# A change to a kernel

A Trainium2 kernel in Tile for eight cores. Each change is traced through the code before it is run; then its result is given, and at the end why.

## The inputs

From the reference program:

~~~python
D_MODEL = 1024
BATCH = 1
SEQ = 256
DEPTH = 2
CTX_LEN = 256
GRID_W = 64
N_DIFF_HEADS = 4
DIFF_HEAD_DIM = 64
DIFF_V_DIM = 2 * DIFF_HEAD_DIM
DIFF_WIDTH = N_DIFF_HEADS * DIFF_V_DIM
ROPE_FREQS = DIFF_HEAD_DIM // 4
ROPE_THETA = 10000.0
Q_BLOCK = 128
POOL_WINDOWS = (2, 4, 8, 16)
N_POOL_GROUPS = len(POOL_WINDOWS)
POOL_GROUP_DIM = D_MODEL // 8
POOL_WIDTH = N_POOL_GROUPS * POOL_GROUP_DIM
MIX_WIDTH = DIFF_WIDTH + POOL_WIDTH
MIX_IN_WIDTH = 3 * DIFF_WIDTH + POOL_WIDTH
CONV_WIDTH = 31
CONV_CH = D_MODEL
D_FF = 2816
N_MOD = 9
N_EVEN = (DEPTH + 1) // 2
N_ODD = DEPTH // 2
ALPHA = (2.0 * DEPTH) ** 0.25
BETA = (8.0 * DEPTH) ** -0.25
FFN_HALF = 0.5
LN_EPS = 1e-5
kernel_name = 'hybrid_diffattn_pool_conformer_dit'
_first_inputs = setup_float32
~~~

The reference program's inputs, by name, type and shape, before any split over the cores:

~~~text
x: bfloat16 [1, 256, 1024]
c: bfloat16 [1, 1024]
ctx: bfloat16 [1, 256, 1024]
c_ctx: bfloat16 [1024]
w_ada: bfloat16 [2, 1024, 9216]
b_ada: bfloat16 [2, 9216]
ln_g: bfloat16 [2, 3, 1024]
ln_b: bfloat16 [2, 3, 1024]
w_ffn_in: bfloat16 [2, 2, 1024, 5632]
w_ffn_out: bfloat16 [2, 2, 2816, 1024]
w_mix_in: bfloat16 [1, 1024, 2048]
w_mix_out: bfloat16 [1, 1024, 1024]
lam_q1: bfloat16 [1, 64]
lam_k1: bfloat16 [1, 64]
lam_q2: bfloat16 [1, 64]
lam_k2: bfloat16 [1, 64]
subln_g: bfloat16 [1, 128]
w_pool: bfloat16 [1, 4, 128, 128]
pool_scale: bfloat16 [1, 512]
w_c1: bfloat16 [1, 1024, 2048]
b_c1: bfloat16 [1, 2048]
w_dw: bfloat16 [1, 31, 1024]
b_dw: bfloat16 [1, 1024]
conv_ln_g: bfloat16 [1, 1024]
conv_ln_b: bfloat16 [1, 1024]
w_c2: bfloat16 [1, 1024, 1024]
b_c2: bfloat16 [1, 1024]
~~~

## The kernel

This version passes the check below. Parts that the changes do not touch are left out, as marked.

~~~python
import math
from contextlib import ExitStack
import ml_dtypes
import numpy as np
import concourse.bass as bass
from concourse import mybir
F32 = mybir.dt.float32
I32 = mybir.dt.int32
BF = mybir.dt.bfloat16
ALU = mybir.AluOpType
AF = mybir.ActivationFunctionType
AX = mybir.AxisListType
G8 = [list(range(8))]
ALPHA = math.sqrt(2.0)
# ... lines 15 to 19 left out
def _rope_tables():
# ... lines 21 to 27 left out
    src = np.where(pair == 0, p + 16, p - 16)
    rot[src, p] = np.where(pair == 0, -1.0, 1.0)
    return np.cos(ang).astype(np.float32), np.sin(ang).astype(np.float32), rot
def _pool_bands():
    out = np.zeros((8, 2, 128, 128), np.float32)
    for r in range(8):
        win, half = (2, 4, 8, 16)[r % 4], r // 4
        for c in range(128):
            pos = half * 128 + c
            lo, hi = max(pos - win // 2, 0), min(pos - win // 2 + win, 256)
# ... lines 38 to 42 left out
def kernel(tc, ins, outs):
# ... lines 44 to 46 left out
    hd = pid % 4
# ... lines 48 to 51 left out
    ET = mybir.EngineType
    with ExitStack() as es:
        sb = es.enter_context(tc.sbuf_pool(name="sb", bufs=1))
        wk = es.enter_context(tc.sbuf_pool(name="wk", bufs=2))
        pm = es.enter_context(tc.psum_pool(name="pm", bufs=3))
        py = es.enter_context(tc.psum_pool(name="py", bufs=2))
        pz = es.enter_context(tc.psum_pool(name="pz", bufs=2))
        pst = es.enter_context(tc.psum_pool(name="pst", bufs=1))
        def T(shape, dt, name):
            return sb.tile(shape, dt, name=name)
        def PS(shape, dt=F32, name="mm"):
            return pm.tile(shape, dt, name=name, tag="mm")
# ... lines 64 to 66 left out
            return ap.unsqueeze(1).to_broadcast([ap.shape[0], k, ap.shape[1]])
        def mrg(ap):
            return ap.rearrange("p k c t -> p k (c t)")
        V, A, PE = nc.vector, nc.scalar, nc.tensor
# ... lines 71 to 78 stand in the diff
        convr = T([128, 8, 2, 16], BF, "convr")
# ... lines 80 to 88 stand in the diff
            return cc.sems[nsem[0] - 1]
        def allgather(dst, src, pat):
            s = sem()
            inc = cc.remote_dma_broadcast_einops(dst, src, remote_sem=s, repeat=pat)
            cc.wait_inc(s, inc, acquire=[dst])
        def alltoall(dst, src, pat):
            s = sem()
            inc = cc.remote_dma_broadcast_einops(dst, src, remote_sem=s, rearrange=pat)
# ... lines 97 to 100 left out
        stH = T([32, 128], BF, "stH")
        stA = T([128, 128], BF, "stA")
        stB = T([128, 128], BF, "stB")
        V.memset(stG[:], 0.0)
        V.memset(stH[:], 0.0)
        V.memset(stA[:], 0.0)
        V.memset(stB[:], 0.0)
        A.dma_start(out=mats[:], in_=c_mats[:])
        A.dma_start(out=stC[0:8, :], in_=ins["c"][:, :].rearrange("o (r f) -> (o r) f", f=128))
        A.dma_start(out=stC[8:16, :], in_=ins["c_ctx"][:].rearrange("(r f) -> r f", f=128))
        A.preload_act_table(AF.Silu)
        adA = wk.tile([128, 8, 1152], BF, name="adA", tag="ada", bufs=1)
        ad0, ad1a, ad1b = adA[:, :, 0:256], adA[:, :, 256:640], adA[:, :, 640:1152]
# ... lines 114 to 116 left out
        def ada_src(l, off, n):
            return ada[l].rearrange("(k p) n -> p k n", p=128)[:, :, bass.ds(pid * n + off, n)]
        def dma(out, in_, after=None):
            d = nc.sync.dma_start(out=out, in_=in_)
            if after is not None:
                tc.add_manual_dep(d.ins, after.ins.name,
                                  mybir.DependencyInfo(mybir.DependencyClass.Sync, mybir.DependencyReason.DATA),
                                  reason="release this group of loads")
            return d
# ... lines 126 to 129 left out
        def ba_rows(st, r, l, off, n):
            dma(st[r:r + n, :], ba[l, bass.ds(pid * n * 128 + off, n * 128)].rearrange("(r f) -> r f", f=128))
        ba_rows(stG, 0, 0, 0, 2)
        ba_rows(stG, 2, 0, 2048, 3)
        class Ffn:
            def __init__(self, l, i):
                self.w1 = wk.tile([128, 8, 2, 352], BF, name="w1", tag="w1", bufs=3)
                self.w2 = wk.tile([128, 3, 1024], BF, name="w2", tag="w2", bufs=3)
                self.src = ins["w_ffn_in"][l, i].rearrange("(k p) (g n) -> p k g n", p=128, g=2)[:, :, :, bass.ds(pid * 352, 352)]
                self.so = ins["w_ffn_out"][l, i]
            def load1(self, kk, g, after=None):
                dma(self.w1[:, kk:kk + 4, g, :], self.src[:, kk:kk + 4, g, :], after)
            def load2(self, after=None):
                dma(self.w2[:, 0:2, :], self.so[0:256, :].rearrange("(j p) n -> p j n", p=128), after)
                dma(self.w2[0:96, 2, :], self.so[256:352, :])
            def load(self, after=None):
                for i, (kk, g) in enumerate(((0, 0), (4, 0), (0, 1), (4, 1))):
                    self.load1(kk, g, after if i == 0 else None)
                self.load2()
        W = [Ffn(0, 0)]
# ... lines 150 to 152 left out
        ident = mats[:, 0, :]
# ... lines 154 to 159 left out
        def warm(n):
            ps = pst.tile([128, 512], F32, name="warm", tag="st")
            for _ in range(n):
                PE.matmul(ps[:], lhsT=junk[:, 0:128], rhs=junk[:], start=True, stop=True)
# ... lines 164 to 178 left out
        for dst, src in ((stA[18:66, :], ins["ln_g"][:].rearrange("l i (k f) -> (l i k) f", f=128)),
                         (stA[66:114, :], ins["ln_b"][:].rearrange("l i (k f) -> (l i k) f", f=128)),
                         (stA[114:122, :], ins["b_c2"][0].rearrange("(k f) -> k f", f=128)),
                         (stA[122:123, :], ins["subln_g"][:])):
            A.dma_start(out=dst, in_=src)
        def modvec(adw, ntile, bias, dst):
            ps = PS([128, ntile, 2])
            for t in range(ntile):
                for k in range(8):
                    PE.matmul(ps[:, t, :], lhsT=adw[:, k, t * 128:(t + 1) * 128], rhs=silc[:, :, k],
                              start=(k == 0), stop=(k == 7))
            loc = wk.tile([128, ntile, 2], F32, name="mloc", tag=f"mloc{ntile}", bufs=1)
            r = V.tensor_tensor(out=loc[:], in0=ps[:], in1=bc(bias, 2), op=ALU.add)
            allgather(dst[:].rearrange("p (r t) s -> p r t s", r=8), loc[:], "R p t s -> S p R t s")
            return r
        s0 = T([128, 8, 2], F32, "s0")
        def to_T(src, a, hi=None):
            ps = [pool.tile([128, 4, 128], BF, name="xT", tag=tag) for pool, tag in ((pm, "mm"), hi or (py, "y"))]
# ... lines 197 to 199 left out
        def mod_in(xt, s):
# ... lines 201 to 204 left out
            for k in range(4, 8):
                A.activation(hm[:, k, :], xt[1][:, k - 4, :], AF.Identity, bias=m0[:, k, s:s + 1], scale=s0[:, k, s:s + 1])
            return hm
        def own_resid(xt, name):
            h = T([128, 8, 16], F32, name)
            for i in range(2):
                V.tensor_scalar(out=h[:, 4 * i:4 * i + 4], in0=xt[i][:, :, bass.ds(pidv * 16, 16)], scalar1=ALPHA, scalar2=None, op0=ALU.mult)
            return h
        gt = T([128, 5, 8], F32, "gt")
        def gate(idx, src_ap, mul):
            V.tensor_scalar(out=gt[:, idx, :], in0=src_ap, scalar1=mul, scalar2=None, op0=ALU.mult)
            return gt[:, idx, :]
        class Chunk:
            def __init__(self, rhs, w, recv):
                self.rhs, self.w, self.recv = rhs, w, recv
            def g_mm(self, j, gu):
                m = 96 if j == 2 else 128
                if j == 0 and gu == 0:
                    self.a = wk.tile([128, 3, 128], BF, name="act", tag="act")
                    self.ps = {}
                if gu == 0:
                    self.ps[j] = PS([128, 2, 128])
                for k in range(8):
                    i = PE.matmul(self.ps[j][0:m, gu, :], lhsT=self.w.w1[:, k, gu, j * 128:j * 128 + m], rhs=self.rhs(k), start=(k == 0), stop=(k == 7))
                if (j, gu) == (1, 0):
# ... lines 230 to 240 stand in the diff
                self.silu(j)
                if mul:
                    self.mul(j)
            def mm2(self, js):
                if 0 in js:
                    self.ys = [py.tile([128, 4, 128], F32, name="y", tag="y") for _ in range(2)]
                for d in range(8):
                    for j in js:
                        m = 96 if j == 2 else 128
                        self.end = PE.matmul(self.ys[d // 4][:, d % 4, :], lhsT=self.w.w2[0:m, j, d * 128:(d + 1) * 128], rhs=self.a[0:m, j, :],
                                  start=(j == 0 and d % 4 == 0), stop=(j == 2), skip_group_check=True)
            def send(self):
                part = wk.tile([128, 8, 8, 16], BF, name="part", tag="part")
                for hh in range(2):
# ... lines 255 to 273 stand in the diff
                if g is None:
                    self.zb, self.z = None, y
                    self.zbap = y
                    A.activation(self.zq[:], y, AF.Square)
                    return
# ... lines 279 to 284 stand in the diff
                self.z, self.zbap = z[:], self.zb[:]
            def stats(self):
                n = self.n
                self.st = pst.tile([128, n], F32, name="st", tag="st")
                self.mu = wk.tile([128, 2, n], F32, name="mu", tag=f"mu{n}", bufs=4)
                for dst, src in ((self.mean, self.zbap), (self.st[:], self.zq[:])):
                    for k in range(8):
                        PE.matmul(dst, lhsT=ones[:], rhs=src[:, k], start=(k == 0), stop=(k == 7))
# ... lines 293 to 299 stand in the diff
                self.zc = wk.tile([128, 8, n], F32, name="zc", tag=f"zc{n}", bufs=4 if n == 16 else 1)
                self.zg = wk.tile([128, 8, n], F32, name="zg", tag=f"zg{n}", bufs=2 if n == 16 else 1)
                V.scalar_tensor_tensor(out=v, in0=st[:], scalar=EPS, in1=self.mu[:, 1, :], op0=ALU.add, op1=ALU.subtract)
                for i, _ in enumerate(rsqrt(self.rs, v, (q[:, 2, :], q[:, 3, :]))):
                    if i == 0:
# ... lines 305 to 323 stand in the diff
        def vec8():
            nv[0] += 1
            return T([128, 8], F32, f"v8_{nv[0]}")
        xt = [to_T(xs, 0)]
        psG = PS([128, 32], BF)
        PE.transpose(psG[:], stG[:], ident[0:32, 0:32])
        vG = T([128, 5], F32, "vG")
        V.tensor_copy(out=vG[:], in_=psG[:, 0:5])
        loc = modvec(ad0, 2, vG[:, 0:2], m0)
        xt.append(to_T(xs, 1))
        warm(5)
        W[0].load1(4, 1, loc)
        W[0].load2()
        for kk in range(0, 8, 4):
# ... lines 338 to 343 stand in the diff
        latA = Chunk(lambda k: hml[0][:, k, :], W[0], a2as[0])
        latB = Chunk(lambda k: hml[1][:, k, :], W[0], a2as[1])
        for gu in range(2):
            for j in range(3):
                latA.g_mm(j, gu)
        for j in range(3):
            latA.silu(j)
            latA.mul(j)
        latA.mm2((0, 1))
        latA.mm2((2,))
        latA.send()
        loc = modvec(ad1a, 3, vG[:, 2:5], m1a)
        for kk in range(0, 8, 4):
            dma(ad1b[:, kk:kk + 4, :], ada_src(0, 5120, 512)[:, kk:kk + 4], loc if kk == 0 else None)
# ... lines 358 to 367 stand in the diff
        lamv = T([128, 4, 64], BF, "lamv")
        wpl = T([128, 128], BF, "wpl")
        def mod_affine(li, shift, scale):
            g, b = vec8(), vec8()
            V.scalar_tensor_tensor(out=g[:], in0=scale, scalar=1.0, in1=lng[:, li * 8:li * 8 + 8], op0=ALU.add, op1=ALU.mult)
            V.scalar_tensor_tensor(out=b[:], in0=scale, scalar=1.0, in1=lnb[:, li * 8:li * 8 + 8], op0=ALU.add, op1=ALU.mult)
            V.tensor_tensor(out=b[:], in0=b[:], in1=shift, op=ALU.add)
            return g, b
        vA = T([128, 128], F32, "vA")
        vH = T([128, 13], F32, "vH")
        lng, lnb = vA[:, 18:66], vA[:, 66:114]
# ... lines 379 to 405 stand in the diff
            mv["g0c"] = gate(1, m1a[:, 0:8, 1], 0.5)
        def mod0b():
            psA = PS([128, 128], BF)
            PE.transpose(psA[:], stA[:], ident)
            V.tensor_copy(out=vA[:], in_=psA[:])
# ... lines 411 to 420 stand in the diff
        def flatten(ev, i):
            V.tensor_copy(out=flat[:, i].rearrange("p k (r t) -> p k r t", r=8), in_=ev[:].rearrange("p r k t -> p k r t"))
        def ctx_in(a, hi):
            t = to_T(cs, a, hi)
# ... lines 425 to 433 stand in the diff
        dma(band[:], c_band[bass.ds(pid, 1)].rearrange("o a p t -> p (o a) t"))
# ... lines 435 to 461 stand in the diff
            for i in range(2):
                V.scalar_tensor_tensor(out=lamt[:], in0=lamv[:, 2 * i, :], scalar=1.0, in1=lamv[:, 2 * i + 1, :], op0=ALU.mult, op1=ALU.mult,
                                       accum_out=lams[:, i:i + 1])
            lame = T([128, 2], F32, "lame")
            nlam = T([128, 1], F32, "nlam")
            A.activation(lame[:], lams[:], AF.Exp)
            V.scalar_tensor_tensor(out=nlam[:], in0=lame[:, 1:2], scalar=-LAM0, in1=lame[:, 0:1], op0=ALU.add, op1=ALU.subtract)
            return nlam
        def proj(out, g, ev):
            for k in range(8):
                i = PE.matmul(out, lhsT=wmi[:, k, g, :], rhs=ev[:, :, k, :], start=(k == 0), stop=(k == 7))
            return i
        qT = T([128, 128], BF, "qT")
        kT = T([128, 4, 128], BF, "kT")
# ... lines 476 to 497 stand in the diff
            for k in range(8):
                i = PE.matmul(pv[:], lhsT=flat[:, a, k, :], rhs=wmi[:, k, 2:4, :].rearrange("p g n -> p (g n)"),
                              start=(k == 0), stop=(k == 7))
            A.copy(out=vs[:, a, :], in_=pv[:, 0:128])
            A.copy(out=us[:, a, :], in_=pv[:, 128:256])
            return i
        def ctx_k(a):
            pk = PS([128, 128])
            i = proj(pk[:], 1, evs[a])
            A.copy(out=kT[:, a, :], in_=pk[:])
            return i
        def ctx_v(a):
            pv = PS([128, 128])
            for k in range(8):
# ... lines 512 to 562 stand in the diff
            PE.matmul(sc[m][:, lo:hi, :], lhsT=qT[m * 64:(m + 1) * 64, :], rhs=kT[m * 64:(m + 1) * 64, lo:hi, :], start=True, stop=True)
# ... lines 564 to 587 stand in the diff
        for m in range(2):
            ppt = PS([128, 4, 128], BF)
            for kt in range(4):
                PE.transpose(ppt[:, kt, :], pex[:, m, kt * 128:(kt + 1) * 128], ident)
            if m == 0:
                V.tensor_copy(out=pT[:, m], in_=ppt[:])
# ... lines 594 to 604 stand in the diff
        V.scalar_tensor_tensor(out=o1[:], in0=po[1][:], scalar=sm[:, 11:12], in1=o0[:], op0=ALU.mult, op1=ALU.add)
        rr = T([128, 4], F32, "rr")
        V.scalar_tensor_tensor(out=o0[:], in0=o1[:], scalar=1.0 / 128.0, in1=o1[:], op0=ALU.mult, op1=ALU.mult, accum_out=rr[:, 0:1])
        A.activation(rr[:, 1:2], rr[:, 0:1], AF.Ln, bias=epsT[:])
        A.activation(rr[:, 2:3], rr[:, 1:2], AF.Exp, scale=-0.5)
        A.preload_act_table(AF.Silu)
        on = T([128, 128], BF, "on")
        V.tensor_scalar(out=on[:], in0=o1[:], scalar1=rr[:, 2:3], scalar2=1.0 - LAM0, op0=ALU.mult, op1=ALU.mult)
        pot = PS([128, 128], BF)
        PE.transpose(pot[:], on[:], ident)
# ... lines 615 to 624 stand in the diff
                for k in range(8):
                    PE.matmul(ps[:, d, :], lhsT=w[:, k, d * 128:(d + 1) * 128], rhs=rhs(k), start=(k == 0), stop=(k == 7))
# ... lines 627 to 652 stand in the diff
        for g in range(2):
            dma(wc1[:, :, g, :], srcc[:, :, g, :])
# ... lines 655 to 667 stand in the diff
        nbg = T([128, 1], F32, "nbg")
        V.tensor_scalar(out=nbg[:], in0=vB[:, 57:58], scalar1=0.5, scalar2=None, op0=ALU.mult)
        zp = T([128, 288], BF, "zp")
# ... lines 671 to 713 stand in the diff
        ca = T([128, 8, 32], F32, "ca")
        ln.norm(vB[:, 0:8])
        ln.out(ca[:], vB[:, 8:16])
# ... lines 717 to 727 stand in the diff
            fsb = wk.tile([16, 1024], BF, name="fsb", tag="fsb")
            for hh in range(2):
                pf = PS([16, 4, 128], BF)
                for k in range(4):
                    PE.transpose(pf[:, k, :], fin[:, 4 * hh + k, :], ident)
                if hh == 0:
                    A.copy(out=fsb[:, 0:512], in_=pf[:].rearrange("p k f -> p (k f)"))
                else:
# ... lines 736 to 749 stand in the diff
        emit(fin0, 0)
        f4[1].fold(g4, h5[:, :, 1, :])
        f4[1].ln.stats()
        emit(finish(f4[1], 1), 1)
~~~

## The check

Each version is built for the chip and then run in the instruction-level simulator with its race detector on. The run must end, and the outputs must be finite and agree with the reference within bounds. A version can fail by a data race, a semaphore race, a deadlock, NaN or inf, wrong values, a read of memory that it has not written, or a refusal by the build. The simulator fills memory that was never written with NaN and refuses most reads of bytes that still belong to an earlier tile. Tile gives a tile its slot at its first write; tiles of one tag take their slots in the order in which the code first writes them, while other ready work may be reordered; a deadlock over slots is found when the kernel is built.

## Change 1, to the kernel above

~~~diff
--- before.py
+++ after.py
@@ -71,8 +71,7 @@
         m0 = T([128, 16, 2], F32, "m0")
         m1a = T([128, 24, 2], F32, "m1a")
         m1b = T([128, 32, 2], F32, "m1b")
-        m2a = T([128, 16, 2], F32, "m2a")
-        m2 = T([128, 56, 2], F32, "m2")
+        m2 = T([128, 72, 2], F32, "m2")
         evs = [T([128, 8, 8, 16], BF, f"ev{i}") for i in range(4)]
         a2as = [T([128, 8, 8, 16], BF, f"a2a{i}") for i in range(4)]
         mixr = T([128, 8, 2, 16], BF, "mixr")
@@ -80,9 +79,9 @@
         outr = [T([128, 1024], BF, f"outr{i}") for i in range(2)]
         cc = es.enter_context(tc.collective(
             replica_groups=G8,
-            shared_outs=[t[:] for t in [m0, m1a, m1b, m2a, m2, mixr, convr] + outr + evs + a2as],
+            shared_outs=[t[:] for t in [m0, m1a, m1b, m2, mixr, convr] + outr + evs + a2as],
             sems=32))
-        es.enter_context(tc.manual_schedule(engines={ET.PE, ET.SP, ET.DVE, ET.Activation}))
+        es.enter_context(tc.manual_schedule(engines={ET.PE, ET.SP, ET.DVE, ET.Activation, ET.Pool}))
         nsem = [0]
         def sem():
             nsem[0] += 1
@@ -230,11 +229,13 @@
                     self.mark = i
             def silu(self, j):
                 m = 96 if j == 2 else 128
-                self.sl = wk.tile([128, 128], F32, name="sl", tag="sl")
-                A.activation(self.sl[0:m, :], self.ps[j][0:m, 0, :], AF.Silu)
+                if j == 0:
+                    self.sl = {}
+                self.sl[j] = wk.tile([128, 128], F32, name="sl", tag="sl", bufs=3)
+                A.activation(self.sl[j][0:m, :], self.ps[j][0:m, 0, :], AF.Silu)
             def mul(self, j):
                 m = 96 if j == 2 else 128
-                V.tensor_tensor(out=self.a[0:m, j, :], in0=self.sl[0:m, :], in1=self.ps[j][0:m, 1, :], op=ALU.mult)
+                V.tensor_tensor(out=self.a[0:m, j, :], in0=self.sl[j][0:m, :], in1=self.ps[j][0:m, 1, :], op=ALU.mult)
             def mm1(self, j, mul=True):
                 self.g_mm(j, 0)
                 self.g_mm(j, 1)
@@ -255,19 +256,19 @@
                     src = self.ys[hh][:].rearrange("p k (s t) -> p s k t", s=8)
                     ks = slice(4 * hh, 4 * hh + 4)
                     if hh == 0:
-                        V.tensor_copy(out=part[:, :, ks, :], in_=src)
+                        self.sent = V.tensor_copy(out=part[:, :, ks, :], in_=src)
                     else:
-                        self.sent = A.copy(out=part[:, :, ks, :], in_=src)
+                        A.copy(out=part[:, :, ks, :], in_=src)
                 alltoall(self.recv[:], part[:], "R p S k t -> S p R k t")
-            def fold(self, g, hres):
+            def fold(self, g, hres, hook=None):
                 zt = pz.tile([128, 9, 16], F32, name="z", tag="z")
                 ps = zt[:, 0:8, :]
                 for r in range(8):
                     PE.matmul(ps.rearrange("p k t -> p (k t)"), lhsT=ident, rhs=self.recv[:, r].rearrange("p k t -> p (k t)"),
                               start=(r == 0), stop=(r == 7))
-                self.ln = Norm(ps, 16, zt[:, 8, :], g, hres)
+                self.ln = Norm(ps, 16, zt[:, 8, :], g, hres, hook)
         class Norm:
-            def __init__(self, y, n, mean, g=None, hres=None):
+            def __init__(self, y, n, mean, g=None, hres=None, hook=None):
                 self.n, self.mean = n, mean
                 self.zb = wk.tile([128, 8, n], BF, name="zb", tag=f"zb{n}")
                 self.zq = wk.tile([128, 8, n], BF, name="zq", tag=f"zq{n}")
@@ -279,6 +280,8 @@
                 t = wk.tile([128, 8, n], F32, name="zt", tag=f"zt{n}")
                 z = wk.tile([128, 8, n], F32, name="zs", tag=f"zs{n}")
                 V.tensor_tensor(out=t[:], in0=y, in1=bc(g, n), op=ALU.mult)
+                if hook is not None:
+                    hook()
                 V.tensor_tensor(out=self.zb[:], in0=t[:], in1=hres, op=ALU.add)
                 A.activation(self.zq[:], self.zb[:], AF.Square)
                 V.tensor_tensor(out=z[:], in0=t[:], in1=hres, op=ALU.add)
@@ -293,7 +296,9 @@
                     if dst is self.mean:
                         V.tensor_copy(out=self.mu[:, 0, :], in_=dst)
                         V.tensor_tensor(out=self.mu[:, 1, :], in0=self.mu[:, 0, :], in1=self.mu[:, 0, :], op=ALU.mult)
-            def norm(self, g, hook=None, at=3):
+            def norm(self, g, hooks=()):
+                hooks = dict(hooks)
+                self.last = hooks.pop(4, None)
                 n, st = self.n, self.st
                 q = wk.tile([128, 4, n], F32, name="nq", tag=f"nq{n}", bufs=4)
                 v, self.rs = q[:, 0, :], q[:, 1, :]
@@ -305,19 +310,21 @@
                         V.tensor_tensor(out=self.zc[:], in0=self.z, in1=bk(self.mu[:, 0, :], 8), op=ALU.subtract)
                     if i == 1:
                         V.tensor_tensor(out=self.zg[:], in0=self.zc[:], in1=bc(g, n), op=ALU.mult)
-                    if i == at and hook is not None:
-                        hook()
+                    if i in hooks:
+                        hooks[i]()
             def out(self, o, b):
                 V.tensor_tensor(out=self.zg[:], in0=self.zg[:], in1=bk(self.rs, 8), op=ALU.mult)
+                if self.last is not None:
+                    self.last()
                 self.done = V.tensor_tensor(out=o, in0=self.zg[:], in1=bc(b, self.n), op=ALU.add)
             def again(self, o, g, b):
                 n = self.n
                 V.tensor_tensor(out=self.zc[:], in0=self.zc[:], in1=bc(g, n), op=ALU.mult)
                 V.tensor_tensor(out=self.zc[:], in0=self.zc[:], in1=bk(self.rs, 8), op=ALU.mult)
                 V.tensor_tensor(out=o, in0=self.zc[:], in1=bc(b, n), op=ALU.add)
-            def send(self, gb, ev, hook=None, at=3):
+            def send(self, gb, ev, hooks=()):
                 hm = wk.tile([128, 8, self.n], BF, name="hmo", tag=f"hmo{self.n}")
-                self.norm(gb[0][:], hook, at)
+                self.norm(gb[0][:], hooks)
                 self.out(hm[:], gb[1][:])
                 allgather(ev, hm[:], "R p k t -> S p R k t")
         nv = [0]
@@ -338,6 +345,9 @@
             dma(ad1a[:, kk:kk + 4, :], ada_src(0, 2048, 384)[:, kk:kk + 4])
         for a in range(2):
             dma(cs[:, a], ins["ctx"][0, a * 128:(a + 1) * 128, :])
+        dma(stA[123:124, :], ins["pool_scale"][:, bass.ds(hd * 128, 128)])
+        ba_rows(stH, 0, 0, 5120, 4)
+        ba_rows(stH, 4, 1, 0, 9)
         hl = [own_resid(t, f"hl{a}") for a, t in enumerate(xt)]
         V.tensor_scalar(out=s0[:], in0=m0[:, 8:16, :], scalar1=1.0, scalar2=None, op0=ALU.add)
         hml = [mod_in(t, 0) for t in xt]
@@ -358,10 +368,6 @@
         wmi = T([128, 8, 4, 128], BF, "wmi")
         srcm = ins["w_mix_in"][0].rearrange("(k p) (g n) -> p k g n", p=128, g=4)[:, :, :, bass.ds(hd * 128, 128)]
         dma(wmi[:, :, 1, :], srcm[:, :, 1, :])
-        dma(stA[123:124, :], ins["pool_scale"][:, bass.ds(hd * 128, 128)])
-        ba_rows(stH, 0, 0, 5120, 4)
-        ba_rows(stH, 4, 1, 0, 2)
-        ba_rows(stH, 6, 1, 2048, 7)
         dma(wmi[:, :, 0, :], srcm[:, :, 0, :])
         rope = T([128, 2, 256], F32, "rope")
         band = T([128, 2, 128], BF, "band")
@@ -379,27 +385,34 @@
         lnA = T([128, 2, 48], F32, "lnA")
         def resid(out, ln, li):
             ln.again(out, lnA[:, 0, li * 8:li * 8 + 8], lnA[:, 1, li * 8:li * 8 + 8])
-        def slot(cur, ln=None, fold=None, gb=None, ev=None, li=None, hout=None, early=(), late=False):
-            for j in range(2):
-                cur.mm1(j)
-                if len(early) > j:
-                    early[j]()
-                if j == int(late) and fold is not None:
-                    fold()
-            l = ln() if ln is not None else None
-            if l is not None and not late:
-                l.stats()
-            cur.mm1(2, l is None)
-            if l is not None:
-                if late:
-                    l.stats()
-                l.send(gb() if callable(gb) else gb, ev, lambda: cur.mul(2), 0 if late else 3)
+        def slot(cur, ln=None, fold=None, gb=None, ev=None, li=None, hout=None, early=(), late=False, nwarm=3):
+            if late:
+                for j in range(2):
+                    cur.mm1(j)
+                    if len(early) > j:
+                        early[j]()
+                fold(None)
+                cur.mm1(2, False)
+                ln().stats()
+                hooks = {0: lambda: cur.mul(2)}
+            else:
+                cur.mm1(0, False)
+                if fold is not None:
+                    fold(lambda: cur.mul(0))
+                else:
+                    cur.mul(0)
+                cur.mm1(1, False)
+                ln().stats()
+                cur.mm1(2, False)
+                hooks = {0: lambda: cur.mul(1), 4: lambda: cur.mul(2)}
+            ln().send(gb() if callable(gb) else gb, ev, hooks)
             cur.mm2((0, 1))
             cur.mm2((2,))
             cur.send()
-            warm(3)
+            if nwarm:
+                warm(nwarm)
             if hout is not None:
-                resid(hout, l, li)
+                resid(hout, ln(), li)
         mv = {}
         def mod0():
             mv["g0l"] = gate(0, m1a[:, 0:8, 0], 0.5)
@@ -411,10 +424,7 @@
             psH = PS([128, 32], BF)
             PE.transpose(psH[:], stH[:], ident[0:32, 0:32])
             V.tensor_copy(out=vH[:], in_=psH[:, 0:13])
-            V.tensor_scalar(out=lnA[:, 0, :], in0=lng, scalar1=ALPHA, scalar2=None, op0=ALU.mult)
-            V.tensor_scalar(out=lnA[:, 1, :], in0=lnb, scalar1=ALPHA, scalar2=None, op0=ALU.mult)
             mv["gbl"] = mod_affine(0, m1a[:, 8:16, 0], m1a[:, 16:24, 0])
-            mv["gbc"] = mod_affine(0, m1a[:, 8:16, 1], m1a[:, 16:24, 1])
             return mv["gbl"]
         hmc, hc = [], []
         flat = T([128, 4, 8, 128], BF, "flat")
@@ -425,9 +435,10 @@
             hmc.append(mod_in(t, 1))
             hc.append(own_resid(t, f"hc{a}"))
         h1 = T([128, 8, 2, 16], F32, "h1")
-        slot(latB, lambda: latA.ln, lambda: latA.fold(mv["g0l"], hl[0][:]), mod0b, evs[0][:], late=True,
+        slot(latB, lambda: latA.ln, lambda hk: latA.fold(mv["g0l"], hl[0][:], hk), mod0b, evs[0][:], late=True,
              early=(lambda: ctx_in(0, (pz, "z")), mod0))
-        g0l, g0c, gbl, gbc = (mv[n] for n in ("g0l", "g0c", "gbl", "gbc"))
+        g0l, g0c, gbl = (mv[n] for n in ("g0l", "g0c", "gbl"))
+        gbc = mod_affine(0, m1a[:, 8:16, 1], m1a[:, 16:24, 1])
         for g in (2, 3):
             dma(wmi[:, :, g, :], srcm[:, :, g, :], latB.sent if g == 2 else None)
         dma(rope[:], c_rope[:, :].rearrange("p (a t) -> p a t", a=2))
@@ -435,27 +446,35 @@
         dma(wpl[:], ins["w_pool"][0, bass.ds(hd, 1)].rearrange("o c d -> (o c) d"))
         for i, nm in enumerate(("lam_q1", "lam_k1", "lam_q2", "lam_k2")):
             dma(lamv[:, i, :], ins[nm][0, :].partition_broadcast(128))
-        ctxA = Chunk(lambda k: hmc[0][:, k, :], W[0], a2as[2])
-        ctxB = Chunk(lambda k: hmc[1][:, k, :], W[0], a2as[3])
-        slot(ctxA, lambda: latB.ln, lambda: latB.fold(g0l, hl[1][:]), gbl, evs[1][:], late=True,
-             early=(lambda: ctx_in(1, (pz, "z")),))
-        W.append(Ffn(0, 1))
-        W[1].load1(0, 0, ctxA.sent)
-        W[1].load1(4, 0)
-        modvec(ad1b, 4, vH[:, 0:4], m1b)
-        slot(ctxB, lambda: ctxA.ln, lambda: ctxA.fold(g0c, hc[0][:]), gbc, evs[2][:], late=True)
-        W[1].load1(0, 1, ctxB.sent)
-        W[1].load1(4, 1)
-        wmo = wk.tile([128, 8, 1024], BF, name="wmo", tag="wsq", bufs=1)
-        srco = ins["w_mix_out"][0].rearrange("(k p) n -> p k n", p=128)
-        dma(wmo[:, 0:2], srco[:, 0:2])
         dma(stB[0:8, :], ins["conv_ln_g"][0].rearrange("(k f) -> k f", f=128))
         dma(stB[8:16, :], ins["conv_ln_b"][0].rearrange("(k f) -> k f", f=128))
         dma(stB[16:47, :], ins["w_dw"][0][:, bass.ds(pid * 128, 128)])
         dma(stB[56:57, :], ins["b_c1"][:, bass.ds(pid * 128, 128)])
         dma(stB[57:58, :], ins["b_c1"][:, bass.ds(pid * 128 + 1024, 128)])
         dma(stB[58:59, :], ins["b_dw"][:, bass.ds(pid * 128, 128)])
-        A.preload_act_table_set("natural_log_exp_and_others")
+        ctxA = Chunk(lambda k: hmc[0][:, k, :], W[0], a2as[2])
+        ctxB = Chunk(lambda k: hmc[1][:, k, :], W[0], a2as[3])
+        slot(ctxA, lambda: latB.ln, lambda hk: latB.fold(g0l, hl[1][:], hk), gbl, evs[1][:], late=True,
+             early=(lambda: ctx_in(1, (pz, "z")),))
+        W.append(Ffn(0, 1))
+        W[1].load1(0, 0, ctxA.sent)
+        W[1].load1(4, 0)
+        modvec(ad1b, 4, vH[:, 0:4], m1b)
+        psB = PS([128, 64], BF)
+        PE.transpose(psB[:], stB[0:64, :], ident[0:64, 0:64])
+        vB = T([128, 64], F32, "vB")
+        V.tensor_copy(out=vB[:], in_=psB[:])
+        dwt = wk.tile([128, 31, 128], BF, name="dwt", tag="big8", bufs=1)
+        def dwt_part(lo, hi):
+            for t in range(lo, hi):
+                nc.gpsimd.tensor_scalar(out=dwt[:, t, :], in0=ident, scalar1=vB[:, 16 + t:17 + t], scalar2=None, op0=ALU.mult)
+        slot(ctxB, lambda: ctxA.ln, lambda hk: ctxA.fold(g0c, hc[0][:], hk), gbc, evs[2][:], late=True, nwarm=0)
+        dwt_part(0, 9)
+        W[1].load1(0, 1, ctxB.sent)
+        W[1].load1(4, 1)
+        wmo = wk.tile([128, 8, 1024], BF, name="wmo", tag="wsq", bufs=1)
+        srco = ins["w_mix_out"][0].rearrange("(k p) n -> p k n", p=128)
+        dma(wmo[:, 0:2], srco[:, 0:2])
         def lam():
             lamt = T([128, 64], F32, "lamt")
             lams = T([128, 2], F32, "lams")
@@ -476,22 +495,24 @@
         vs = T([128, 4, 128], BF, "vs")
         us = T([128, 2, 128], BF, "us")
         psq = pz.tile([128, 2, 128], F32, name="psq", tag="z")
-        def lat_qk(a):
+        def lat_k(a):
             pk = PS([128, 128])
             proj(pk[:], 1, evs[a])
             raw = wk.tile([128, 128], BF, name="raw", tag="raw")
             A.copy(out=raw[:], in_=pk[:])
             t1 = wk.tile([128, 128], F32, name="rt1", tag="rt1")
+            return raw, t1, pk
+        def rope_cos(t1, pk, a):
             V.tensor_tensor(out=t1[:], in0=pk[:], in1=rope[:, 0, a * 128:(a + 1) * 128], op=ALU.mult)
-            i = proj(psq[:, a, :], 0, evs[a])
-            return raw, t1, i
         def rotate(raw):
             pr = PS([128, 128])
             PE.matmul(pr[:], lhsT=mats[:, 1, :], rhs=raw[:], start=True, stop=True)
             return pr
-        def rope_add(out, t1, pr, sin):
+        def rope_sin(pr, sin):
             t2 = wk.tile([128, 128], F32, name="rt2", tag="rt2")
             V.tensor_tensor(out=t2[:], in0=pr[:], in1=sin, op=ALU.mult)
+            return t2
+        def rope_add(out, t1, t2):
             V.tensor_tensor(out=out, in0=t1[:], in1=t2[:], op=ALU.add)
         def lat_vu(a):
             pv = PS([128, 256])
@@ -512,51 +533,46 @@
                 PE.matmul(pv[:], lhsT=flat[:, a, k, :], rhs=wmi[:, k, 2, :], start=(k == 0), stop=(k == 7))
             (A.copy if a == 2 else V.tensor_copy)(out=vs[:, a, :], in_=pv[:])
         ad2 = wk.tile([128, 8, 1152], BF, name="ad2", tag="ada", bufs=1)
-        raw0, t10, mk = lat_qk(0)
-        raw1, t11, mk = lat_qk(1)
+        flatten(evs[0], 0)
+        flatten(evs[1], 1)
         half = pidv // 4
         qsrc = psq[:, bass.ds(half, 1), :].rearrange("p o t -> p (o t)")
-        flatten(evs[0], 0)
+        raw0, t10, pk0 = lat_k(0)
+        rope_cos(t10, pk0, 0)
+        proj(psq[:, 0, :], 0, evs[0])
+        raw1, t11, pk1 = lat_k(1)
         ctxB.fold(g0c, hc[1][:])
+        A.preload_act_table_set("natural_log_exp_and_others")
+        rope_cos(t11, pk1, 1)
+        proj(psq[:, 1, :], 0, evs[1])
+        pr0 = rotate(raw0)
+        t20 = rope_sin(pr0, rope[:, 1, 0:128])
+        rope_add(kT[:, 0, :], t10, t20)
+        ctxB.ln.stats()
+        pr1 = rotate(raw1)
         lat_vu(0)
-        flatten(evs[1], 1)
         qraw = wk.tile([128, 128], BF, name="raw", tag="qraw")
-        V.tensor_copy(out=qraw[:], in_=qsrc)
-        ctxB.ln.stats()
-        ctxB.ln.send(gbc, evs[3][:])
+        t1q = wk.tile([128, 128], F32, name="rt1", tag="rt1q")
+        tmp = {}
+        def sin1():
+            tmp[1] = rope_sin(pr1, rope[:, 1, 128:256])
+        ctxB.ln.send(gbc, evs[3][:], {
+            0: lambda: V.tensor_copy(out=qraw[:], in_=qsrc),
+            2: lambda: V.tensor_tensor(out=t1q[:], in0=qsrc, in1=rope[:, 0, bass.ds(half * 128, 128)], op=ALU.mult),
+            3: sin1, 4: lambda: rope_add(kT[:, 1, :], t11, tmp[1])})
+        dwt_part(9, 22)
         for kk in (2, 4, 6):
             dma(wmo[:, kk:kk + 2], srco[:, kk:kk + 2], ctxB.ln.done if kk == 2 else None)
-        def ada2(off, n, c0, c1):
-            return ada_src(1, off, n)[:, :, c0:c1]
-        dma(ad2[:, :, 0:256], ada2(0, 256, 0, 256))
+        def ada2(c0, c1):
+            return ada_src(1, 0, 1152)[:, :, c0:c1]
+        dma(ad2[:, :, 0:256], ada2(0, 256))
         W[1].load2()
-        dma(ad2[:, :, 256:704], ada2(2048, 896, 0, 448))
-        pr = rotate(raw0)
-        rope_add(kT[:, 0, :], t10, pr, rope[:, 1, 0:128])
-        pr = rotate(raw1)
-        rope_add(kT[:, 1, :], t11, pr, rope[:, 1, 128:256])
-        pr = rotate(qraw)
-        t1q = wk.tile([128, 128], F32, name="rt1", tag="rt1q")
-        V.tensor_tensor(out=t1q[:], in0=qsrc, in1=rope[:, 0, bass.ds(half * 128, 128)], op=ALU.mult)
-        rope_add(qT[:], t1q, pr, rope[:, 1, bass.ds(half * 128, 128)])
-        flatten(evs[2], 2)
+        dma(ad2[:, :, 256:704], ada2(256, 704))
         lat_vu(1)
         ctx_k(2)
-        psB = PS([128, 64], BF)
-        PE.transpose(psB[:], stB[0:64, :], ident[0:64, 0:64])
-        vB = T([128, 64], F32, "vB")
-        V.tensor_copy(out=vB[:], in_=psB[:])
-        nlam = lam()
-        dwt = wk.tile([128, 31, 128], BF, name="dwt", tag="big8", bufs=1)
-        def dwt_part(lo, hi):
-            for t in range(lo, hi):
-                nc.gpsimd.tensor_scalar(out=dwt[:, t, :], in0=ident, scalar1=vB[:, 16 + t:17 + t], scalar2=None, op0=ALU.mult)
-        dwt_part(0, 16)
-        pp = PS([128, 128])
-        for tt in range(2):
-            PE.matmul(pp[:], lhsT=us[:, tt, :], rhs=band[:, tt, :], start=(tt == 0), stop=(tt == 1))
-        pld = T([128, 128], BF, "pld")
-        V.tensor_copy(out=pld[:], in_=pp[:])
+        pr = rotate(qraw)
+        t2q = rope_sin(pr, rope[:, 1, bass.ds(half * 128, 128)])
+        rope_add(qT[:], t1q, t2q)
         sc = [py.tile([128, 4, 128], F32, name="sc", tag="y") for _ in range(2)]
         sm = T([128, 14], F32, "sm")
         def scores(m, lo, hi):
@@ -564,24 +580,31 @@
             return sc[m][:, lo:hi, :].rearrange("p a t -> p (a t)")
         for m in range(2):
             V.tensor_reduce(out=sm[:, m:m + 1], in_=scores(m, 0, 3), axis=AX.X, op=ALU.max)
+        flatten(evs[2], 2)
+        pp = PS([128, 128])
+        for tt in range(2):
+            PE.matmul(pp[:], lhsT=us[:, tt, :], rhs=band[:, tt, :], start=(tt == 0), stop=(tt == 1))
+        pld = T([128, 128], BF, "pld")
+        V.tensor_copy(out=pld[:], in_=pp[:])
         ctx_v(2)
-        pp2 = PS([128, 128])
-        PE.matmul(pp2[:], lhsT=wpl[:], rhs=pld[:], start=True, stop=True)
-        mixs = T([128, 8, 2, 16], BF, "mixs")
-        V.tensor_scalar(out=mixs[:, :, 1, :], in0=pp2[:].rearrange("p (s t) -> p s t", s=8),
-                        scalar1=vA[:, 123:124], scalar2=None, op0=ALU.mult)
+        warm(2)
         ctx_k(3)
         for m in range(2):
             V.tensor_reduce(out=sm[:, 2 + m:3 + m], in_=scores(m, 3, 4), axis=AX.X, op=ALU.max)
-        warm(3)
         V.tensor_tensor(out=sm[:, 4:6], in0=sm[:, 0:2], in1=sm[:, 2:4], op=ALU.max)
         V.tensor_scalar(out=sm[:, 6:8], in0=sm[:, 4:6], scalar1=-0.125, scalar2=None, op0=ALU.mult)
         pex = T([128, 2, 512], BF, "pex")
         for m in range(2):
             A.activation(pex[:, m, :], sc[m][:].rearrange("p a t -> p (a t)"), AF.Exp, bias=sm[:, 6 + m:7 + m], scale=0.125,
                          accum_out=sm[:, 8 + m:9 + m])
+        pp2 = PS([128, 128])
+        PE.matmul(pp2[:], lhsT=wpl[:], rhs=pld[:], start=True, stop=True)
+        mixs = T([128, 8, 2, 16], BF, "mixs")
         flatten(evs[3], 3)
         ctx_v(3)
+        V.tensor_scalar(out=mixs[:, :, 1, :], in0=pp2[:].rearrange("p (s t) -> p s t", s=8),
+                        scalar1=vA[:, 123:124], scalar2=None, op0=ALU.mult)
+        nlam = lam()
         pT = T([128, 2, 4, 128], BF, "pT")
         po = [pz.tile([128, 128], F32, name="po", tag="z") for _ in range(2)]
         rl = sm[:, 10:12]
@@ -594,11 +617,12 @@
             else:
                 A.copy(out=pT[:, m, 0:2], in_=ppt[:, 0:2, :])
                 V.tensor_copy(out=pT[:, m, 2:4], in_=ppt[:, 2:4, :])
-            for kt in range(4):
-                PE.matmul(po[m][:], lhsT=pT[:, m, kt, :], rhs=vs[:, kt, :], start=(kt == 0), stop=(kt == 3))
             V.reciprocal(out=sm[:, 10 + m:11 + m], in_=sm[:, 8 + m:9 + m])
             if m == 1:
                 V.tensor_tensor(out=sm[:, 11:12], in0=sm[:, 11:12], in1=nlam[:], op=ALU.mult)
+        for m in range(2):
+            for kt in range(4):
+                PE.matmul(po[m][:], lhsT=pT[:, m, kt, :], rhs=vs[:, kt, :], start=(kt == 0), stop=(kt == 3))
         o0 = T([128, 128], F32, "o0")
         o1 = T([128, 128], F32, "o1")
         V.tensor_scalar(out=o0[:], in0=po[0][:], scalar1=sm[:, 10:11], scalar2=None, op0=ALU.mult)
@@ -615,10 +639,8 @@
         mk = V.tensor_scalar(out=mixs[:, :, 0, :], in0=pot[:].rearrange("p (s t) -> p s t", s=8),
                         scalar1=vA[:, 122:123], scalar2=None, op0=ALU.mult)
         alltoall(mixr[:], mixs[:], "R p S c t -> S p R c t")
-        dma(ad2[:, :, 704:1152], ada2(2048, 896, 448, 896), mk)
-        dwt_part(16, 31)
-        for a, c in enumerate((latA, latB)):
-            resid(h1[:, :, a, :], c.ln, 0)
+        dma(ad2[:, :, 704:1152], ada2(704, 1152), mk)
+        dwt_part(22, 31)
         def square_mm(w, rhs, g5, hres, gb, evp):
             ps = pz.tile([128, 9, 32], F32, name="ysq", tag="z")
             for d in range(8):
@@ -627,26 +649,29 @@
             ln0 = Norm(ps[:, 0:8, 0:16], 16, ps[:, 8, 0:16], g5, hres[:, :, 0, :])
             ln0.stats()
             ln0.send(gb, evp)
-            warm(6)
             return ln0, Norm(ps[:, 0:8, 16:32], 16, ps[:, 8, 16:32], g5, hres[:, :, 1, :])
         mixv = mixr[:].rearrange("p (c h) x t -> p h x c t", c=2)
         gb = mod_affine(1, m1b[:, 8:16, 0], m1b[:, 16:24, 0])
         g2 = gate(2, m1b[:, 24:32, 0], 0.5)
         h2 = T([128, 8, 2, 16], F32, "h2")
+        for i in range(2):
+            V.tensor_scalar(out=lnA[:, i, :], in0=vA[:, 18 + 48 * i:66 + 48 * i], scalar1=ALPHA, scalar2=None, op0=ALU.mult)
+        for a, c in enumerate((latA, latB)):
+            resid(h1[:, :, a, :], c.ln, 0)
         lnm = square_mm(wmo, lambda k: mixv[:, k % 4, k // 4], m1b[:, 0:8, 0], h1, gb, evs[0][:])
-        modvec(ad2[:, :, 0:256], 2, vH[:, 4:6], m2a)
+        modvec(ad2, 9, vH[:, 4:13], m2)
+        warm(5)
         W.append(Ffn(1, 0))
         f2 = [Chunk(lambda k, a=a: evs[a][:, :, k, :], W[1], a2as[a]) for a in range(2)]
         f3 = [Chunk(lambda k, a=a: evs[2 + a][:, :, k, :], W[2], a2as[2 + a]) for a in range(2)]
         slot(f2[0], lambda: lnm[1], None, gb, evs[1][:], 1, h2[:, :, 1, :])
         resid(h2[:, :, 0, :], lnm[0], 1)
-        gb2 = mod_affine(2, m2a[:, 0:8, 0], m2a[:, 8:16, 0])
+        gb2 = mod_affine(2, m2[:, 0:8, 0], m2[:, 8:16, 0])
         W[2].load1(0, 0, f2[0].sent)
         for kk, g in ((4, 0), (0, 1), (4, 1)):
             W[2].load1(kk, g)
-        modvec(ad2[:, :, 256:1152], 7, vH[:, 6:13], m2)
         h3 = T([128, 8, 2, 16], F32, "h3")
-        slot(f2[1], lambda: f2[0].ln, lambda: f2[0].fold(g2, h2[:, :, 0, :]), gb2, evs[2][:], 2, h3[:, :, 0, :])
+        slot(f2[1], lambda: f2[0].ln, lambda hk: f2[0].fold(g2, h2[:, :, 0, :], hk), gb2, evs[2][:], 2, h3[:, :, 0, :])
         W[2].load2(f2[1].sent)
         wc1 = T([128, 8, 2, 128], BF, "wc1")
         srcc = ins["w_c1"][0].rearrange("(k p) (g n) -> p k g n", p=128, g=2)[:, :, :, bass.ds(pid * 128, 128)]
@@ -655,13 +680,13 @@
         wc2 = wk.tile([128, 8, 1024], BF, name="wc2", tag="wsq", bufs=1)
         srcw = ins["w_c2"][0].rearrange("(k p) n -> p k n", p=128)
         dma(wc2[:, 0:2], srcw[:, 0:2])
-        slot(f3[0], lambda: f2[1].ln, lambda: f2[1].fold(g2, h2[:, :, 1, :]), gb2, evs[3][:], 2, h3[:, :, 1, :])
+        slot(f3[0], lambda: f2[1].ln, lambda hk: f2[1].fold(g2, h2[:, :, 1, :], hk), gb2, evs[3][:], 2, h3[:, :, 1, :])
         for kk in (2, 4, 6):
             dma(wc2[:, kk:kk + 2], srcw[:, kk:kk + 2], f3[0].sent if kk == 2 else None)
-        g3 = gate(3, m2[:, 0:8, 0], 0.5)
-        gb3 = mod_affine(3, m2[:, 8:16, 0], m2[:, 16:24, 0])
+        g3 = gate(3, m2[:, 16:24, 0], 0.5)
+        gb3 = mod_affine(3, m2[:, 24:32, 0], m2[:, 32:40, 0])
         h4 = T([128, 8, 2, 16], F32, "h4")
-        slot(f3[1], lambda: f3[0].ln, lambda: f3[0].fold(g3, h3[:, :, 0, :]), gb3, evs[0][:], 3, h4[:, :, 0, :])
+        slot(f3[1], lambda: f3[0].ln, lambda hk: f3[0].fold(g3, h3[:, :, 0, :], hk), gb3, evs[0][:], 3, h4[:, :, 0, :])
         W.append(Ffn(1, 1))
         W[3].load1(0, 0, f3[1].sent)
         W[3].load1(4, 0)
@@ -671,43 +696,47 @@
         V.memset(zp[:, 0:15], 0.0)
         V.memset(zp[:, 271:288], 0.0)
         zcv = T([128, 8, 2, 16], BF, "zcv")
-        def glu(a):
+        def glu_mm(a):
             pa = [PS([128, 128]) for _ in range(2)]
             for g in (1, 0):
                 for k in range(8):
                     PE.matmul(pa[g][:], lhsT=wc1[:, k, g, :], rhs=evs[a][:, :, k, :], start=(k == 0), stop=(k == 7))
             sg = wk.tile([128, 128], F32, name="sg", tag="sg")
             A.activation(sg[:], pa[1][:], AF.Tanh, bias=nbg[:], scale=0.5)
+            return pa, sg
+        def glu(a, pa, sg):
             V.tensor_scalar(out=sg[:], in0=sg[:], scalar1=0.5, scalar2=0.5, op0=ALU.mult, op1=ALU.add)
             V.scalar_tensor_tensor(out=zp[:, 15 + a * 128:143 + a * 128], in0=pa[0][:], scalar=vB[:, 56:57], in1=sg[:], op0=ALU.add, op1=ALU.mult)
         def dwconv(pc, lo, hi, taps):
             for t in taps:
                 PE.matmul(pc[:, 0:hi - lo], lhsT=dwt[:, t, :], rhs=zp[:, t + lo:t + hi], start=(t == 0), stop=(t == 30))
         bdw = vB[:, 58:59]
-        glu(0)
+        gl = glu_mm(0)
         f3[1].fold(g3, h3[:, :, 1, :])
+        glu(0, *gl)
         pc = py.tile([128, 144], F32, name="pc", tag="y")
-        dwconv(pc, 0, 112, range(0, 12))
+        dwconv(pc, 0, 112, range(0, 3))
         f3[1].ln.stats()
         f3[1].ln.send(gb3, evs[1][:])
         W[3].load1(0, 1, f3[1].ln.done)
         W[3].load1(4, 1)
         W[3].load2()
-        dwconv(pc, 0, 112, range(12, 31))
+        dwconv(pc, 0, 112, range(3, 31))
+        warm(7)
         resid(h4[:, :, 1, :], f3[1].ln, 3)
         V.tensor_scalar(out=zcv[:, 0:7, 0, :], in0=pc[:, 0:112].rearrange("p (s t) -> p s t", t=16), scalar1=bdw, scalar2=None, op0=ALU.add)
         bg = vec8()
-        V.tensor_tensor(out=bg[:], in0=vA[:, 114:122], in1=m2[:, 24:32, 0], op=ALU.mult)
+        V.tensor_tensor(out=bg[:], in0=vA[:, 114:122], in1=m2[:, 40:48, 0], op=ALU.mult)
         h4b = T([128, 8, 2, 16], F32, "h4b")
         V.tensor_tensor(out=mrg(h4b[:]), in0=mrg(h4[:]), in1=bc(bg[:], 32), op=ALU.add)
-        glu(1)
+        glu(1, *glu_mm(1))
         pc = py.tile([128, 144], F32, name="pc", tag="y")
         dwconv(pc, 112, 256, range(31))
         V.tensor_scalar(out=zcv[:, 7, 0, :], in0=pc[:, 0:16], scalar1=bdw, scalar2=None, op0=ALU.add)
         V.tensor_scalar(out=zcv[:, :, 1, :], in0=pc[:, 16:144].rearrange("p (s t) -> p s t", t=16), scalar1=bdw, scalar2=None, op0=ALU.add)
         alltoall(convr[:], zcv[:], "R p S c t -> S p R c t")
-        gb = mod_affine(4, m2[:, 32:40, 0], m2[:, 40:48, 0])
-        g4 = gate(4, m2[:, 48:56, 0], 0.5)
+        gb = mod_affine(4, m2[:, 48:56, 0], m2[:, 56:64, 0])
+        g4 = gate(4, m2[:, 64:72, 0], 0.5)
         pcm = pz.tile([128, 32], F32, name="pcm", tag="z")
         ln = Norm(mrg(convr[:]), 32, pcm[:])
         ln.stats()
@@ -717,11 +746,11 @@
         cact = T([128, 8, 32], BF, "cact")
         A.activation(cact[:], ca[:], AF.Silu)
         h5 = T([128, 8, 2, 16], F32, "h5")
-        lnc = square_mm(wc2, lambda k: cact[:, k, :], m2[:, 24:32, 0], h4b, gb, evs[2][:])
+        lnc = square_mm(wc2, lambda k: cact[:, k, :], m2[:, 40:48, 0], h4b, gb, evs[2][:])
         f4 = [Chunk(lambda k, a=a: evs[2 + a][:, :, k, :], W[3], a2as[a]) for a in range(2)]
-        def finish(c, a, hook=None):
+        def finish(c, a, hooks=()):
             fin = wk.tile([128, 8, 16], BF, name="fin", tag="fin")
-            c.ln.norm(lng[:, 40:48], hook)
+            c.ln.norm(lng[:, 40:48], hooks)
             c.ln.out(fin[:], lnb[:, 40:48])
             return fin
         def emit(fin, a):
@@ -736,14 +765,15 @@
                     V.tensor_copy(out=fsb[:, 512:1024], in_=pf[:].rearrange("p k f -> p (k f)"))
             allgather(outr[a][:], fsb[:], "R p c -> S (R p) c")
             nc.sync.dma_start(out=outs[0][0, a * 128:(a + 1) * 128], in_=outr[a][:])
+        warm(6)
         slot(f4[0], lambda: lnc[1], None, gb, evs[3][:], 4, h5[:, :, 1, :])
         resid(h5[:, :, 0, :], lnc[0], 4)
-        f4[1].mm1(0)
-        f4[0].fold(g4, h5[:, :, 0, :])
-        f4[1].mm1(1)
+        f4[1].mm1(0, False)
+        f4[0].fold(g4, h5[:, :, 0, :], lambda: f4[1].mul(0))
+        f4[1].mm1(1, False)
         f4[0].ln.stats()
         f4[1].mm1(2, False)
-        fin0 = finish(f4[0], 0, lambda: f4[1].mul(2))
+        fin0 = finish(f4[0], 0, {0: lambda: f4[1].mul(1), 4: lambda: f4[1].mul(2)})
         f4[1].mm2((0, 1))
         f4[1].mm2((2,))
         f4[1].send()
~~~

### Trace

1. Hunks in order:
- `m2a` goes and `m2` grows to 72 columns. `shared_outs` loses one entry. Pool joins `manual_schedule`.
- `self.sl` becomes a dict of three slots.
- `sent` moves to the Vector copy.
- `fold` and `Norm` take a hook; `norm` takes a dict, and key 4 fires inside `out`.
- The `pool_scale` and `stH` loads move up, and `stH` rows 4 to 12 become one 9-row load.
- `slot` is rewritten.
- `lnA` and `gbc` move later.
- The `stB` loads, `vB` and `dwt` move up.
- `lat_qk` is split, and the attention order changes.
- The `h1` residual moves later.
- One `modvec(ad2, 9, ...)` replaces two calls, and the `m2` slices shift.
- `glu` is split, warms move, and the final section uses hooks.

2. Is the merged modulation the same data? Core r loads `ada_src(1, 0, 1152)`, columns r*1152 to r*1152+1151, in pieces 0:256, 256:704 and 704:1152, which together cover all 1152. Tile t of core r lands at `m2` index r*9+t, global column (9r+t)*128. First: r=0, t=0 gives 0. Middle: r=3, t=4 gives 31, column 3968 = 3*1152+512. Last: r=7, t=8 gives 71.
The bias is `ba_rows(stH, 4, 1, 0, 9)`, which starts at r*1152 and fills rows 4 to 12, matching `vH[:, 4:13]`. The old offset 2048 is 16 tiles, so old `m2[:, 0:8]` becomes 16:24 and old 48:56 becomes 64:72. The uses 16:24, 24:32, 32:40, 40:48, 48:56, 56:64 and 64:72 all shift by 16. `gb2` reads 0:8 and 8:16, as `m2a` did. The numbers agree.

3. Does every hook fire? The old code ran its hook at `at=3` by default to multiply j=2, so the rsqrt generator reaches i=3, and keys 0, 2 and 3 exist. Key 4 is popped into `self.last` and called in `out`, even if the generator reached 4. In the early slot `mul(0)` runs in the fold hook or the else branch, `mul(1)` at key 0 and `mul(2)` in `out`, all before `cur.mm2`. For `fold(None)` the late path already ran `mul` in `mm1`. `finish` passes the same keys. `Norm` with `g is None` returns before the hook, but no such call passes one.

4. Can three live `sl` tiles lose one? `silu(0)` resets the dict and j=0,1,2 take three slots. A fourth first write is the next chunk's `silu(0)`, whose predecessor's `mul(0)` is earlier in program order. Growth is 512 bytes per partition; the total cannot be formed.

5. Do the three "mm" PSUM slots ever wait on a reader that stands later in program order?
- Early slot: `ps[0]` is freed by the fold hook, `ps[1]` and `ps[2]` stay live through the norm. Two are held and nothing else allocates "mm" there.
- First late slot: `ps[2]` is live while `mod0b` takes `psA` and `psH`, three in all; `ps[0]` and `ps[1]` were read by their `mul`.
- Attention: pk0 in slot 0, pk1 in slot 1, pr0 in slot 2. pr1 needs pk0, read by `rope_cos(t10, pk0, 0)` and the raw copy, both earlier. The `lat_vu(0)` tile needs pk1, read by `rope_cos(t11, pk1, 1)`, earlier. `lat_vu(1)` takes pr0's slot, read by `t20`. `ctx_k(2)` takes pr1's or the `lat_vu(0)` tile's; their readers, `sin1` inside the send and the two `A.copy` calls, are also earlier.
- `pp2` stays live across `ctx_v(3)`: two held. `glu_mm(0)` holds two, and `f3[1].fold` allocates only "z".

No wait points forward.

6. The "z" and "st" tags. `psq` is first written by `proj(psq[:, 0, :], 0, evs[0])`, before `ctxB.fold`, so `psq` and ctxB's `zt` hold the two slots. `po` needs both; their readers (the key 0 and key 2 hooks, the multiply into `t` in `Norm`, and the mean copy) precede it. For "st", `warm(2)`, `warm(5)`, `warm(6)` and `warm(7)` each come after the norm that reads the statistic.
`psq[:, 1]` opens with start=True in the bank that holds the finished `psq[:, 0]`. The Trainium skill's PSUM page says that this clears bits and not data, and the first group is already closed, so half 0 survives.

7. Does deferring `h1` starve `zc16`? Four buffers hold latA, latB, ctxA and ctxB. A fifth arises in `ln0.send` inside `square_mm`. Both `resid(h1[:, :, a, :], c.ln, 0)` calls precede that, freeing latA and latB, and the same holds for `nq16`. `lnA` is written from `vA` just before its first use there; its slices 18:66 and 66:114 are `lng` and `lnb`. `gbc` is now built after the first slot, where `vA` already exists, and before its first use.

8. Is anything read before it is written in the attention part? `flatten(evs[0], 0)` and `flatten(evs[1], 1)` precede `lat_vu(0)` and `lat_vu(1)`; flattens 2 and 3 precede `ctx_v(2)` and `ctx_v(3)`. `kT[:, 1]` is written by the key 4 hook from `tmp[1]`, set at key 3. `qT` is written before `scores`. `pld` precedes `pp2`, and `nlam` precedes its multiply. Both `us` halves are written before `pp`. The `po` loop follows both `pT` fills.
Each new product has at most one PSUM tensor input (`qsrc` with `rope`, `pr` with sin), so the two-PSUM-input trap does not arise.

9. `vB` and `dwt`. The `stB` loads are issued before the ctxA slot and the transpose follows `modvec(ad1b...)`; rows with no load were zeroed by `V.memset(stB[:], 0.0)`. `dwt_part` covers 0:9, 9:22 and 22:31, all 31 taps, before `dwconv`. `dwt` is SBUF, its inputs are `ident` and `vB`, and Pool touches no PSUM. The earlier owner of "big8" is left out; its readers cannot be checked here.

10. Pool in program order. If collective sends or waits sit on Pool, each core lists them in the same order, and the `dwt_part` calls wait only on earlier work (`vB`, `ident`). No printed instruction forms a cycle.

11. Remote overwrites of `evs` and `a2as`. A peer's `ln0.send` into `evs[0]` follows its receipt of this core's `mixs`. That send follows `mk`, which comes after all flattens on Vector and, through `qT`, `kT` and the scores, after the projections. `evs[1]`, rewritten in slot f2[0], has the same cover. Later `evs[2]` and `evs[3]` rewrites follow folds or `convr` exchanges that postdate their readers. `m2` is written once. One fewer semaphore is drawn from 32.

12. Moving `self.sent` to the Vector copy only changes when the loads are released; the weight loads still follow Tile's own dependencies on `w1`, `w2` and `wsq`. The Exp/Ln preload stands after ctxB's Silu and Square, and before `lam()` and the Exp calls.

13. No fault was met. The riskiest new access is the delayed read of `pr1` and `psq` from hooks inside ctxB's send, closed by `3: sin1, 4: lambda: rope_add(kT[:, 1, :], t11, tmp[1])`, which runs before `lat_vu(1)`, `scores` and `po`. The remaining doubt is the unseen "big8" owner and what manual ordering of Pool does to the collectives. The forecast is a pass.

Verdict before the run: it passes the check (chance of passing: 80 in 100).

### Result

The version passed the check.

## Why change 1 passed

A near version read memory that it had not written, or went out of bounds:

~~~text
concourse.bass_interp.WorkerFailure: Worker process crashed during simulation: 1 (exit code 1), 2 (exit code 1), 3 (exit code 1), 4 (exit code 1), 5 (exit code 1), 6 (exit code 1), 7 (exit code 1), 8 (exit code 1)
Worker 1 raised RuntimeError: Attempt to read data for sbuf tensor sl_1580 (id: 175) accessed memory that's potentially conflicting with
- sl_1521 (line 232, id: 172)
~~~

From that version to this one (the hunks that bear on the fault; 4 others are left out):

~~~diff
--- before.py
+++ after.py
@@ -230,9 +230,11 @@
             def silu(self, j):
                 m = 96 if j == 2 else 128
-                self.sl = wk.tile([128, 128], F32, name="sl", tag="sl")
-                A.activation(self.sl[0:m, :], self.ps[j][0:m, 0, :], AF.Silu)
+                if j == 0:
+                    self.sl = {}
+                self.sl[j] = wk.tile([128, 128], F32, name="sl", tag="sl", bufs=3)
+                A.activation(self.sl[j][0:m, :], self.ps[j][0:m, 0, :], AF.Silu)
             def mul(self, j):
                 m = 96 if j == 2 else 128
-                V.tensor_tensor(out=self.a[0:m, j, :], in0=self.sl[0:m, :], in1=self.ps[j][0:m, 1, :], op=ALU.mult)
+                V.tensor_tensor(out=self.a[0:m, j, :], in0=self.sl[j][0:m, :], in1=self.ps[j][0:m, 1, :], op=ALU.mult)
             def mm1(self, j, mul=True):
                 self.g_mm(j, 0)
~~~

The tightest place is the SiLU staging tile. With deferred multiplies, `cur.mm1(1, False)` writes the tile for j=1 and `cur.mm1(2, False)` the tile for j=2 before the hooks `0: lambda: cur.mul(1), 4: lambda: cur.mul(2)` run; the tile for j=0 is read before either is written, by the fold hook or, in a slot without a fold, by `cur.mul(0)`. Each `mul(j)` must therefore find its own tile. The lines that secure this are `self.sl[j] = wk.tile([128, 128], F32, name="sl", tag="sl", bufs=3)` and the read `in0=self.sl[j][0:m, :]`. A fourth tile is the next chunk's j=0, and by then the `mul(0)` that frees its slot has been written.

The near version kept one name, `self.sl`, in a pool with `bufs=2`. There `mul(1)`, called after `silu(2)`, would take the j=2 tile, of which only 96 partitions are written, and read all 128. The message reports a read of `sl_1580` that is potentially conflicting with `sl_1521`, an earlier tile of the tag: rows 96 to 127, which the j=2 SiLU does not write, still belonged to it. The message does not name the reading instruction, but in the printed code only `mul` reads `sl`, and only `mul(1)` on the j=2 tile reads rows that the SiLU left unwritten. The rule is the checker's refusal of bytes that belong to an earlier tile, and the message shows it. The four other hunks are left out as not bearing on the fault, so what they change cannot be checked here.

On a chip. No chip run of this version is shown, and a pass in the simulator leaves that open.

The trace in hindsight. The forecast was right. Step 4 decided it, with step 3 placing each multiply; step 4 tests slot reuse but does not spell out the partial 96-row tile. Step 5 names only the fold hook as what frees `ps[0]`; in slots without a fold the direct `cur.mul(0)` does, and its count of two held stands. Step 9 rested on the left-out owner of "big8" and step 10 on unseen Pool work; the pass settles both for the simulator only.

To carry over. When a consumer is deferred past the next producer, check that each deferred call names its own tile and that the tag has a slot for every tile still unread, above all where a later tile is written on fewer partitions.
